# A change to a kernel

A Trainium2 kernel in raw Bass. Each change is traced through the code before it is run; then its result is given, and at the end why.

## The inputs

From the reference program:

~~~python
D_MODEL = 1024
BATCH = 1
SEQ = 256
DEPTH = 2
MIX_WIDTH = D_MODEL
N_MIXERS = 4
GROUP_WIDTH = MIX_WIDTH // N_MIXERS
BLOCK = 128
ROPE_THETA = 500000.0
NEG_INF = -1e30
EPS = 1e-6
DIFF_HEADS = 4
DIFF_DV = GROUP_WIDTH // DIFF_HEADS
DIFF_DK = DIFF_DV // 2
DIFF_ROPE = DIFF_DK // 4
MLA_HEADS = 4
MLA_NOPE = GROUP_WIDTH // MLA_HEADS
MLA_ROPE = MLA_NOPE // 2
MLA_V = GROUP_WIDTH // MLA_HEADS
MLA_Q_LORA = GROUP_WIDTH
MLA_KV_LORA = GROUP_WIDTH // 2
SGU_GROUPS = 4
SGU_CHUNK = 128
SGU_GROUP_DIM = GROUP_WIDTH // SGU_GROUPS
DIL_HEADS = 4
DIL_HD = GROUP_WIDTH // DIL_HEADS
DIL_ROPE = DIL_HD // 4
DIL_BRANCHES = ((128, 1), (512, 4), (2048, 16))
PEER_HEADS = 8
PEER_TOPK = 16
N_KEYS = 128
N_EXPERTS = N_KEYS * N_KEYS
PEER_DQ = 128
PEER_CHUNK = 128
A_QK = DIFF_HEADS * 2 * DIFF_DK
A_V = DIFF_HEADS * DIFF_DV
IN_WIDTH = sum(IN_SPLIT_SIZES)
kernel_name = 'hybrid_parallel_heads_peer'
_drawn_inputs = setup_inputs
def setup_inputs(seed: int = 0) -> dict:
    key = jax.random.key(seed)
    ks = jax.random.split(key, 24)
    def nrm(k, shape, scale):
        return jax.random.normal(k, shape, jnp.float32) * scale
    def gain(k, shape):
        return 1.0 + 0.02 * jax.random.normal(k, shape, jnp.float32)
    L = DEPTH
    return {
        'x': nrm(ks[0], (BATCH, SEQ, D_MODEL), 1.0),
        'w_in': nrm(ks[1], (L, D_MODEL, IN_WIDTH), D_MODEL ** -0.5),
        'w_out': nrm(ks[2], (L, MIX_WIDTH, D_MODEL), MIX_WIDTH ** -0.5),
        'norm_mix': gain(ks[3], (L, D_MODEL)),
        'norm_ffn': gain(ks[4], (L, D_MODEL)),
        'diff_lambda': nrm(ks[5], (L, 4, DIFF_DK), 0.1),
        'diff_head_norm': gain(ks[6], (L, A_V)),
        'mla_q_norm': gain(ks[7], (L, MLA_Q_LORA)),
        'mla_kv_norm': gain(ks[8], (L, MLA_KV_LORA)),
        'mla_w_uq': nrm(ks[9], (L, MLA_Q_LORA, MLA_HEADS * (MLA_NOPE + MLA_ROPE)), MLA_Q_LORA ** -0.5),
        'mla_w_ukv': nrm(ks[10], (L, MLA_KV_LORA, MLA_HEADS * (MLA_NOPE + MLA_V)), MLA_KV_LORA ** -0.5),
        'mla_out_norm': gain(ks[11], (L, GROUP_WIDTH)),
        'sgu_v_norm': gain(ks[12], (L, GROUP_WIDTH)),
        'sgu_w': nrm(ks[13], (L, SGU_GROUPS, SGU_CHUNK, SGU_CHUNK), SGU_CHUNK ** -0.5),
        'sgu_b': gain(ks[14], (L, SGU_GROUPS, SGU_CHUNK)),
        'sgu_out_norm': gain(ks[15], (L, GROUP_WIDTH)),
        'dil_out_norm': gain(ks[16], (L, GROUP_WIDTH)),
        'peer_w_q': nrm(ks[17], (L, D_MODEL, PEER_HEADS * PEER_DQ), D_MODEL ** -0.5),
        'peer_sub_keys': nrm(ks[18], (L, 2, N_KEYS, PEER_DQ // 2), (PEER_DQ // 2) ** -0.5),
        'peer_u': nrm(ks[19], (L, N_EXPERTS, D_MODEL), D_MODEL ** -0.5),
        'peer_v': nrm(ks[20], (L, N_EXPERTS, D_MODEL), PEER_HEADS ** -0.5),
        'final_norm': gain(ks[21], (D_MODEL,)),
    }
def setup_inputs(seed=0):
    import zlib
    import numpy as np
    out = dict(_drawn_inputs(seed))
    spreads = {}
    factors = {'diff_head_norm': 36.256,
     'mla_q_norm': 3.21,
     'mla_out_norm': 29.964,
     'sgu_v_norm': 100.371,
     'sgu_b': 72.81,
     'sgu_out_norm': 30.063,
     'dil_out_norm': 28.299,
     'final_norm': 20.578,
     'norm_ffn': 15.313}
    for name, (base, spread) in spreads.items():
        noise = np.random.default_rng([zlib.crc32(name.encode()), seed]).standard_normal(out[name].shape)
        drawn = base * np.exp(spread * noise) if base else spread * noise
        out[name] = __import__('jax').numpy.asarray(drawn.astype(out[name].dtype))
    for name, factor in factors.items():
        out[name] = (out[name] * factor).astype(out[name].dtype)
    return out
~~~

## The kernel

This version passes the check below. Parts that the changes do not touch are left out, as marked.

~~~python
import math
from contextlib import ExitStack
import numpy as np
import concourse.bass as bass
from concourse import mybir
def bass_hybrid_trunk_peer(
    nc: bass.Bass,
    x_in: bass.AP,
    w_in: bass.AP,
    w_out: bass.AP,
    w_q: bass.AP,
    columns: bass.AP,
# ... lines 13 to 27 left out
):
# ... lines 29 to 33 left out
    P = 128
    L = w_in.shape[0]
    D = x_in.shape[1]
    T = x_in.shape[0] // P
    S = x_in.shape[0]
    KC = D // P
    IN_W = w_in.shape[2]
    CH = 512
    EPS = 1e-6
    GROUP = D // 4
    Z_AQ, Z_AV, Z_CQ, Z_KPE, Z_U, Z_V, Z_DQ, Z_DV = 0, 512, 768, 1152, 1184, 1440, 1696, 2208
    C_MIX, C_QKV, C_OUT, C_SGUB, NCOL = 0, 8, 11, 19, 23
    R_SGU, R_LAM, NROW = 0, GROUP, GROUP + 128
    HEADS = 4
    MQ = 96
    PH, TOPK, NKEY = 8, 16, 128
    PICKS = PH * TOPK
    SLOTS = 8
    ROUNDS = PICKS // SLOTS
    NW = 8
    WC = IN_W // NW
    W_SLOTS = 2
# ... lines 56 to 61 left out
    LATE = ROUNDS - AHEAD
# ... lines 63 to 68 left out
    MIX_AT = {"diff": 0, "mla": GROUP, "dil": 3 * GROUP}
# ... lines 70 to 75 left out
    BETWEEN = {4: [("qkT", "diff")], 5: [("mq",), ("mkv",)]}
    def v_jobs(t):
        def of(g):
            return [("scores", g, n) for n in range(len(score_maps(g, t)))]
# ... lines 80 to 96 stand in the diff
    ctx = ExitStack()
    with ctx:
        def sb(name, shape, dt=fp32):
            return ctx.enter_context(nc.sbuf_tensor(name, shape, dt))
        x = sb("x", [P, T, D])
        wide = sb("wide", [P, T, D])
        hT = sb("hT", [P, KC, P])
        z = sb("z", [P, IN_W])
        ring = sb("ring", [P, W_SLOTS, KC, WC])
# ... lines 106 to 108 left out
        qT = {"diff": sb("qT_diff", [P, 2, P]), "dil": sb("qT_dil", [P, 2, P]), "mla": sb("qT_mla", [P, 4, P])}
        kT = {"diff": sb("kT_diff", [P, 2, S]), "dil": sb("kT_dil", [P, 2, S]), "mla": sb("kT_mla", [P, 4, S])}
# ... lines 111 to 119 left out
        col = sb("col", [P, NCOL])
# ... lines 121 to 125 left out
        id_sb = sb("id_sb", [P, P])
# ... lines 127 to 134 stand in the diff
        neg_max = {g: sb(f"neg_max_{g}", [P, MAPS[g]]) for g in GROUPS}
# ... lines 136 to 148 left out
        diag = sb("diag", [P, NPE, P])
# ... lines 150 to 155 stand in the diff
        probsT = z[:, 0:HEADS * T * P]
        ffn_gain = z[:, Z_V:Z_V + D]
# ... lines 158 to 175 left out
        v_bank = [ctx.enter_context(nc.psum_tensor(f"v_bank{i}", [P, CH], fp32)) for i in range(BANKS)]
        s_bank = [ctx.enter_context(nc.psum_tensor(f"s_bank{i}", [P, CH], fp32)) for i in range(BANKS)]
        pe_sum = [ctx.enter_context(nc.psum_tensor(f"pe_sum{i}", [P, CH], fp32)) for i in range(2)]
        const_loaded = ctx.enter_context(nc.semaphore("const_loaded"))
        id_loaded = ctx.enter_context(nc.semaphore("id_loaded"))
        x_loaded = [ctx.enter_context(nc.semaphore(f"x_loaded{i}")) for i in range(T)]
# ... lines 182 to 184 left out
        head_loaded = [ctx.enter_context(nc.semaphore(f"head_loaded{i}")) for i in range(W_SLOTS)]
# ... lines 186 to 194 left out
            def go(self, ins, s, n=1):
                ins.then_inc(s, n)
                self.value[id(s)] = self.value.get(id(s), 0) + n
            def link(self, ins, s):
                self.go(ins, s)
                self.eng.wait_ge(s, self.value[id(s)])
# ... lines 201 to 206 left out
        def head_chunk(sp, c, layer):
            one = slice(layer, layer + 1) if isinstance(layer, int) else bass.ds(layer, 1)
            src = w_in[one].rearrange("o (k p) n -> p (o k) n", p=P)[:, :, c * WC:(c + 1) * WC]
            sp.dma_start(ring[:, c, :, :], src).then_inc(head_loaded[c], 16)
        sets = [[], []]
        def steps_with(which_set):
            taken = sets[which_set]
            def sem(name):
                s = ctx.enter_context(nc.semaphore(f"{name}_{which_set}"))
                taken.append(s)
# ... lines 217 to 222 stand in the diff
            s_filled, s_emptied = sem("s_filled"), sem("s_emptied")
# ... lines 224 to 229 stand in the diff
            queries_turned = sem("queries_turned")
            mk_ready = sem("mk_ready")
            h_ready = sem("h_ready")
# ... lines 233 to 242 left out
            mix_done = sem("mix_done")
# ... lines 244 to 258 left out
            dots_gelud = sem("dots_gelud")
# ... lines 260 to 266 stand in the diff
                    one = slice(layer, layer + 1) if isinstance(layer, int) else bass.ds(layer, 1)
                    q_at, kk = slice(t * P, (t + 1) * P), keys(t)
                    mix = wide[:, t, :]
                def z_chunk(end):
# ... lines 271 to 284 stand in the diff
                    if not pre:
                        return
                    if not gat:
                        for c in range(1, W_SLOTS):
                            head_chunk(sp, c, 0)
# ... lines 290 to 315 stand in the diff
                    own = Counted(act)
                    taken_jobs = []
                    A = nc.scalar
                    def take(*job):
                        n = len(taken_jobs)
                        assert S_JOBS[n] == job, (S_JOBS[n], job)
                        taken_jobs.append(job)
                        act.wait_ge(s_filled, n + 1)
                        return s_bank[n % BANKS]
# ... lines 325 to 346 left out
                    if t == 0:
                        act.dma_start(col[:, :], columns[one].rearrange("o p n -> p (o n)")).then_inc(small_loaded, 16)
                        act.dma_start(row[:, :], rows[one].to_broadcast([P, NROW])).then_inc(small_loaded, 16)
                        act.dma_start(lay[:, :], layer_consts[one].rearrange("o p n -> p (o n)")).then_inc(small_loaded, 16)
                        act.dma_start(uq_sb[:, :, :], w_uq[one].rearrange("o (k p) n -> p (o k) n", p=P)).then_inc(small_loaded, 16)
                        act.dma_start(ukv_sb[:, :], w_ukv[one].rearrange("o p n -> p (o n)")).then_inc(small_loaded, 16)
                        act.dma_start(sgu_sb[:, :, :], sgu_wt[one].rearrange("o s g t -> s (o g) t")).then_inc(small_loaded, 16)
# ... lines 354 to 362 stand in the diff
                            for k in range(4 * j, 4 * j + 4):
                                ins = A.activation(hT[:, k, :], bank[:, k % 4 * P:(k % 4 + 1) * P], ACT.Copy,
# ... lines 365 to 375 stand in the diff
                    def exps(g):
                        act.wait_ge(masked, GROUPS.index(g) + 1)
                        s = unit_view(g)
                        for m in range(MAPS[g]):
                            own.go(A.activation(s[:, m, :], s[:, m, :], ACT.Exp, bias=neg_max[g][:, m:m + 1],
                                                accum_out=den[g][:, m:m + 1]), exped[g])
# ... lines 382 to 388 left out
                    def queries_keys(g):
                        bank = take("qkT", g)[:, :].rearrange("p (b q) -> p b q", b=4)
                        own.go(A.activation(qT[g][:, :, :], bank[:, 0:2, :], ACT.Copy), queries_turned)
                        own.go(A.activation(kT[g][:, :, q_at], bank[:, 2:4, :], ACT.Copy), s_emptied)
# ... lines 393 to 407 stand in the diff
                    square(z[:, Z_V:Z_V + GROUP], squares[:, 0:GROUP], 3)
                    own.go(A.activation(mq[:, :, :].rearrange("p h e -> p (h e)"), take("mq")[:, 0:HEADS * MQ], ACT.Copy), s_emptied)
                    bank = take("mkv")[:, :].rearrange("p (h e) -> p h e", h=HEADS)
# ... lines 411 to 428 stand in the diff
                    make_diags(1)
                    act.wait_ge(mix_done, 1)
                    for h in range(HEADS):
                        square(mix[:, 64 * h:64 * h + 64], scores[:, 0, 64 * h:64 * h + 64], 4 + h)
# ... lines 433 to 443 stand in the diff
                    make_diags(2)
                    by_half = key_scores.rearrange("p (h c) n -> p h c n", c=2)
                    for j in range(2):
                        bank = take("peerq", j)
                        own.go(A.activation(peer_qT[:, 4 * j:4 * j + 4, :], bank[:, :].rearrange("p (h q) -> p h q", h=4), ACT.Copy), s_emptied)
                        for c in range(2):
# ... lines 450 to 455 stand in the diff
                def tensor_program(pe):
                    summed = [0]
                    finite_cols = mask_sb[:, :, :].rearrange("p m k -> p (m k)")[:, 0:CH]
                    def sum_round(g):
                        for j, b in enumerate(PE_SLOTS):
                            pe.wait_ge(diag_made, g * NPE + (j + 1))
                            pe.wait_ge(row_loaded[b], (g_layer * (2 * T * ROUNDS) + g + (2 * gt + 1) * ROUNDS) * 16 + 16)
                            for c in range(2):
                                last = nc.tensor.matmul(pe_sum[c][:, :], diag[:, j, :], gathered[:, b, c * CH:(c + 1) * CH],
                                                        start=False, stop=False)
                            last.then_inc(pe_slots_free, 1)
                    def sum_rows(n):
                        if gat:
                            if not summed[0]:
                                for c in range(2):
                                    nc.tensor.matmul(pe_sum[c][:, :], zeros[:, :], finite_cols, start=True, stop=False)
                            rounds(pe, summed[0], n, sum_round)
                            summed[0] += n
                            if summed[0] == ROUNDS:
                                for c in range(2):
                                    nc.tensor.matmul(pe_sum[c][:, :], zeros[:, :], finite_cols, start=False, stop=True).then_inc(pe_summed, 1)
# ... lines 477 to 480 left out
                    def fill(side, *job):
                        n = counts[side]
                        jobs, emptied, bank = (V_JOBS, v_emptied, v_bank) if side == "v" else (S_JOBS, s_emptied, s_bank)
                        assert jobs[n] == job, (jobs[n], job)
                        counts[side] += 1
                        if n >= BANKS:
                            pe.wait_ge(emptied, n + 1 - BANKS)
                        return bank[n % BANKS]
                    def v_done(*job):
                        pe.wait_ge(v_emptied, V_AT[job] + 1)
                    def s_done(*job):
                        pe.wait_ge(s_emptied, S_AT[job] + 1)
                    def transposes(bank, blocks, rows_out=P):
# ... lines 494 to 508 stand in the diff
                        transposes(bank, [z[:, at + b * P:at + (b + 1) * P] for b in range(4)]).then_inc(s_filled, 1)
# ... lines 510 to 524 left out
                    def turn_and_weigh(g):
# ... lines 526 to 531 left out
                        for n in range(t + 1):
                            bank = fill("s", "turn", g, n)
                            transposes(bank, blocks[4 * n:4 * n + 4]).then_inc(s_filled, 1)
                        bank = fill("v", "pv", g)
                        s_done("turn", g, t)
                        if g != "mla":
                            pe.wait_ge(values_ready, 1 if g == "diff" else 2)
                        for h in range(HEADS):
                            for k in range(t + 1):
                                at = (h * (t + 1) + k) * P
# ... lines 542 to 556 stand in the diff
                            pe.wait_ge(latents_ready, 1)
                            transposes(fill("v", "cT"), [cn[:, j * P:(j + 1) * P] for j in range(3)]).then_inc(v_filled, 1)
# ... lines 559 to 562 left out
                            for j in range(2):
                                last = nc.tensor.matmul(bank[:, 0:HEADS * MQ], cT[:, j, :], uq_sb[:, j, :], start=(j == 0), stop=(j == 1))
                            last.then_inc(s_filled, 1)
# ... lines 566 to 573 stand in the diff
                    for j, src in enumerate((mq, mk)):
# ... lines 575 to 580 stand in the diff
                    if t == 0:
                        pe.wait_ge(sgu_masked, 1)
                    pe.wait_ge(gate_normed, 1)
                    for g in range(4):
                        last = nc.tensor.matmul(bank[:, 64 * g:64 * g + 64], sgu_sb[:, g, :],
                                                z[:, Z_V + 64 * g:Z_V + 64 * g + 64], start=True, stop=True)
# ... lines 587 to 592 stand in the diff
                        turn_wide("mixT", j)
                    for c in range(2):
# ... lines 595 to 598 left out
                        for k in range(KC):
                            last = nc.tensor.matmul(bank[:, :], hT[:, k, :], w_kept[:, c, k, :], start=(k == 0), stop=(k == KC - 1))
# ... lines 601 to 606 stand in the diff
                    for j in range(2):
                        bank = fill("s", "peerq", j)
# ... lines 609 to 611 left out
                        for i in range(4):
                            for k in range(KC):
                                last = nc.tensor.matmul(bank[:, i * P:(i + 1) * P], w_kept[:, 2 + j, k, i * P:(i + 1) * P], hT[:, k, :],
                                                        start=(k == 0), stop=(k == KC - 1))
                            if i == 3:
                                last.then_inc(s_filled, 1)
                            if j == 0 and i % 2:
                                sum_rows(1)
                        for c in range(2):
                            bank = fill("s", "keys", 2 * j + c)
                            s_done("peerq", j)
                            part = slice(64 * c, 64 * c + 64)
                            for i in range(4):
# ... lines 625 to 632 stand in the diff
                    taken_jobs = []
                    consumed = [0]
                    def take(*job):
                        n = len(taken_jobs)
                        assert V_JOBS[n] == job, (V_JOBS[n], job)
                        taken_jobs.append(job)
                        dve.wait_ge(v_filled, n + 1)
                        return v_bank[n % BANKS]
# ... lines 641 to 686 left out
                    def mean(name, at, n, src, width, s):
                        first = POWERS[name][0] + at
                        own.link(V.tensor_scalar(ms[:, first:first + n], src, 1.0 / width, EPS, ALU.mult, ALU.add), s)
                    def stat(name, at=0, n=1):
# ... lines 691 to 701 stand in the diff
                    if t == 0:
# ... lines 703 to 709 left out
                        own.link(V.tensor_tensor(lam[:, :], lam[:, :], lay[:, 0:1], ALU.add), vector_step)
# ... lines 711 to 717 stand in the diff
                    wait_rstd("latent")
                    own.link(V.tensor_scalar(cn[:, 0:256], z[:, Z_CQ:Z_CQ + 256], stat("latent"), None, ALU.mult), vector_step)
# ... lines 720 to 756 left out
                    if not gat:
# ... lines 758 to 764 stand in the diff
                    v = z[:, Z_V:Z_V + GROUP]
# ... lines 766 to 781 left out
                    consume(1)
# ... lines 783 to 789 stand in the diff
                    wait_rstd("mixed")
# ... lines 791 to 795 left out
                    for c in range(2):
                        if c:
                            consume(1)
                        bank = take("proj", c)
# ... lines 800 to 806 stand in the diff
                    wait_rstd("ffn")
# ... lines 808 to 876 left out
                def gpsimd_program(pool):
# ... lines 878 to 915 left out
                    def issue_ahead():
                        before = (LATE - 1 + ROUNDS) * SLOTS if gat else 0
                        used = ALL_SUMS if gat else 0
                        def ahead_round(g):
# ... lines 920 to 925 stand in the diff
                                pool.wait_ge(slots_free, ALL_SUMS - NDVE + DVE_SLOTS.index(b) + 1)
                            elif gat:
                                pool.wait_ge(pe_slots_free, ROUNDS * NPE + PE_SLOTS.index(b) + 1)
                            fetch(0, b, before + b, t, experts_u)
                        rounds(pool, 1, AHEAD - 1, ahead_round)
                        pool.wait_ge(experts_ready, 2)
# ... lines 932 to 938 stand in the diff
# ... lines 939 to 946 left out
                        own.link(G.tensor_tensor(high, part[2], part[3], ALU.add), done)
# ... lines 948 to 954 stand in the diff
                    if not gat:
                        pool.wait_ge(const_loaded, 3 * 16)
                    if t == 0:
                        pool.wait_ge(small_loaded, 7 * 16)
                        own.link(G.tensor_tensor(sgu_sb[:, :, :], sgu_sb[:, :, :], bc(tri_sb[:, :], 1, 4), ALU.mult), sgu_masked)
                    pool.wait_ge(s_emptied, S_AT["z", z_chunk(Z_AV)] + 1)
                    rotate(z[:, 0:512].rearrange("p (n e) -> p n e", e=32), 16, 4, 0, rotated["diff"])
                    issue_until(4)
# ... lines 963 to 968 stand in the diff
                    pool.wait_ge(mk_ready, 1)
                    own.link(G.tensor_copy(mk[:, :, 64:MQ], bc(z[:, Z_KPE:Z_KPE + 32], 1, HEADS)), rotated["mla"])
                    issue_until(8)
                    pool.wait_ge(s_emptied, S_AT["z", NW - 1] + 1)
                    rotate(z[:, Z_DQ:Z_DQ + 512].rearrange("p (n e) -> p n e", e=64), 8, 8, 4, rotated["dil"])
                    issue_until(13)
                    power("mixed")
# ... lines 976 to 979 left out
                with nc.Block() as block:
                    @block.sync
                    def _(sp):
# ... lines 983 to 996 left out
        with nc.Block() as block:
            @block.sync
            def _(sp):
                sp.dma_start(x[:, 0, :], x_in[0:P, :]).then_inc(x_loaded[0], 16)
                sp.dma_start(id_sb[:, :], identity).then_inc(id_loaded, 16)
                head_chunk(sp, 0, 0)
            @block.gpsimd
            def _(pool):
                nc.gpsimd.memset(zeros[:, :], 0.0).then_inc(const_made, 1)
                nc.gpsimd.memset(half_neg[:, :], -0.5).then_inc(const_made, 1)
# ... lines 1007 to 1009 left out
# ... lines 1010 to 1018 stand in the diff
# ... lines 1019 to 1021 left out
        with nc.Block() as block:
            @block.sync
            def _(sp):
                gain = final_gain.rearrange("(o n) -> o n", o=1).to_broadcast([P, D])
                sp.dma_start(z[:, 0:D], gain).then_inc(final_row, 16)
                for t in range(T):
                    sp.wait_ge(final_out, t + 1)
# ... lines 1029 to 1048 left out
    P, T = 128, seq // 128
# ... lines 1050 to 1053 left out
    for window, dil in ((128, 1), (512, 4), (2048, 16)):
# ... lines 1055 to 1074 left out
    A = np.asarray
    L, seq, D = w_in.shape[0], x.shape[1], x.shape[2]
# ... lines 1077 to 1106 left out
~~~

## The check

Each version is built for the chip and then run in the instruction-level simulator with its race detector on. The run must end, and the outputs must be finite and agree with the reference within bounds. A version can fail by a data race, a semaphore race, a deadlock, NaN or inf, wrong values, a read of memory that it has not written, or a refusal by the build. The simulator fills memory that was never written with NaN and refuses most reads of bytes that still belong to an earlier tile. The race detector takes semaphore waits and drains, with what follows from them, as order. Queue order serves between TensorE's matmuls and transposes, except in the row-tile case below; on another engine it does not order a compute instruction's write after an earlier compute instruction's read, whatever the distance. It also counts as data races, when nothing orders them, two engines on one PSUM bank and 32-partition quadrant, reads included; two matmuls from different row tiles of one tiling mode into one bank and quadrant; and two Pool instructions in which different Q7 cores both read or both write the same 16 partitions, the cores being counted from each operand's start partition. A wait on an engine's compute instruction covers its earlier compute instructions. Most reads of SBUF or PSUM bytes last written under another tensor's name are refused, padding included.

## Change 1, to the kernel above

~~~diff
--- before.py
+++ after.py
@@ -80,17 +80,23 @@
         jobs = [("cT",)] + of("diff") + of("dil") + [("pv", "diff")] + of("mla")
         jobs += [("pv", "dil"), ("sgu",), ("pv", "mla"), ("proj", 0), ("proj", 1)]
         return jobs
-    def s_jobs(t):
+    def s_jobs(t, both, z_kept):
         def turn(g):
             return [("turn", g, n) for n in range(t + 1)]
-        jobs = [("hT", 0), ("hT", 1)]
+        def more(*chunks):
+            return [("next z", c) for c in chunks] if both else []
+        jobs = [] if z_kept else [("hT", 0), ("hT", 1)]
         for c in range(NW):
             jobs += [("z", c)] + BETWEEN.get(c, [])
-        jobs += [("qkT", "dil")] + turn("diff")
-        jobs += [("mlaT", 0), ("mlaT", 1)] + turn("dil") + turn("mla")
-        jobs += [("mixT", 0), ("mixT", 1), ("h2T", 0), ("h2T", 1)]
+        if both:
+            jobs += [("next hT", 0), ("next hT", 1)]
+        jobs += [("qkT", "dil")] + more(0) + turn("diff")
+        jobs += [("mlaT", 0), ("mlaT", 1)] + more(1) + turn("dil") + turn("mla") + more(2, 3)
+        jobs += [("mixT", 0), ("mixT", 1)] + more(4) + [("h2T", 0), ("h2T", 1)]
         for j in range(2):
             jobs += [("peerq", j), ("keys", 2 * j), ("keys", 2 * j + 1)]
+            if j == 0:
+                jobs += more(*range(5, NW))
         return jobs
     POWERS = {"mix_in": (0, 1), "latent": (1, 2), "gate": (3, 1), "mixed": (4, 7), "ffn": (11, 1), "final": (12, 2)}
     POWER_AT = {name: n for n, name in enumerate(POWERS)}
@@ -127,8 +133,8 @@
         iota16 = sb("iota16", [P, TOPK])
         iota16_i = sb("iota16_i", [P, TOPK], mybir.dt.int32)
         half_neg = sb("half_neg", [P, 8])
-        ms = sb("ms", [P, 14])
-        rstd = sb("rstd", [P, 14])
+        ms = sb("ms", [P, 15])
+        rstd = sb("rstd", [P, 15])
         sumsq = sb("sumsq", [P, 16])
         signal = sb("signal", [P, 4])
         rot = sb("rot", [P, 4, 64])
@@ -150,6 +156,8 @@
         zeros = sb("zeros", [P, P])
         SPARE = SLOTS * D // (KC * WC)
         flat_gathered = gathered[:, :, :].rearrange("p b d -> p (b d)")
+        next_hT = wide[:, 1, :].rearrange("p (k q) -> p k q", k=KC)
+        z_next = ring[:, 0, :, :].rearrange("p k n -> p (k n)")
         spare = [flat_gathered[:, i * KC * WC:(i + 1) * KC * WC].rearrange("p (k n) -> p k n", k=KC) for i in range(SPARE)]
         squares = scores[:, 1, 0:D]
         score_of = {"diff": scores[:, 0, :], "dil": scores[:, 1, 0:D], "mla": scores[:, 1, D:2 * D]}
@@ -217,6 +225,8 @@
                 return s
             small_loaded = sem("small_loaded")
             ffn_loaded = sem("ffn_loaded")
+            next_loaded = [sem(f"next_loaded{i}") for i in range(NW)]
+            next_squared, next_ms, next_rstd, next_h = sem("next_squared"), sem("next_ms"), sem("next_rstd"), sem("next_h")
             chunk_loaded = [sem(f"chunk_loaded{i}") for i in range(W_SLOTS)]
             kept_loaded = [sem(f"kept_loaded{i}") for i in range(4)]
             v_filled, v_emptied = sem("v_filled"), sem("v_emptied")
@@ -224,6 +234,7 @@
             squared = sem("squared")
             ms_ready = sem("ms_ready")
             rstd_ready = sem("rstd_ready")
+            scalar_step = sem("scalar_step")
             vector_step = sem("vector_step")
             gpsimd_step = sem("gpsimd_step")
             values_ready = sem("values_ready")
@@ -260,7 +271,8 @@
             def step(pre, gat, nxt):
                 layer, t = pre if pre else (None, None)
                 g_layer, gt = gat if gat else (None, None)
-                V_JOBS, S_JOBS = (v_jobs(t), s_jobs(t)) if pre else ([], [])
+                both, z_kept = gat is None, pre == (0, 1)
+                V_JOBS, S_JOBS = (v_jobs(t), s_jobs(t, both, z_kept)) if pre else ([], [])
                 V_AT = {job: n for n, job in enumerate(V_JOBS)}
                 S_AT = {job: n for n, job in enumerate(S_JOBS)}
                 if pre:
@@ -271,14 +283,24 @@
                     return (end - 1) // WC
                 def unit_view(g):
                     return score_of[g][:, 0:MAPS[g] * kk].rearrange("p (m k) -> p m k", m=MAPS[g])
+                def power_at(name):
+                    return POWER_AT[name] - (1 if z_kept else 0)
+                def squares_by(n):
+                    return n + (0 if z_kept else 1)
                 def chunk_place(c):
                     if c < W_SLOTS:
-                        return ring[:, c, :, :], head_loaded[c], (layer * T + (t + 1)) * 16, None
-                    n = W_SLOTS + (0 if gat else SPARE)
+                        steps = 1 if both else layer * T + t
+                        return ring[:, c, :, :], head_loaded[c], steps * 16, None
+                    n = W_SLOTS + (SPARE if both else 0)
                     if c % n >= W_SLOTS:
                         i = c % n - W_SLOTS
                         return spare[i], spare_loaded[i], 16 * (c // n + 1), (c - n if c >= n else None)
                     return ring[:, c % n, :, :], chunk_loaded[c % n], 16 * (c // n), c - n
+                def next_place(c):
+                    places = [ring[:, 1, :, :]] + spare
+                    i, before = c % len(places), c - len(places)
+                    last = max(k for k in range(NW) if k % (W_SLOTS + SPARE) == i + 1)
+                    return places[i], next_loaded[c], S_AT["next z", before] if before >= 0 else S_AT["z", last]
                 def sync_program(sp):
                     for s in sets[1 - which_set]:
                         nc.sync.sem_clear(s)
@@ -290,26 +312,37 @@
                         sp.dma_start(mask_sb[:, :, :], masks).then_inc(const_loaded, 16)
                         sp.dma_start(rope_sb[:, :, :, :], rope).then_inc(const_loaded, 16)
                         sp.dma_start(tri_sb[:, :], triangle).then_inc(const_loaded, 16)
-                    for c in range(W_SLOTS, NW):
-                        src = w_in[one].rearrange("o (k p) n -> p (o k) n", p=P)[:, :, c * WC:(c + 1) * WC]
+                        for i in range(1, T):
+                            sp.dma_start(x[:, i, :], x_in[i * P:(i + 1) * P, :]).then_inc(x_loaded[i], 16)
+                    def w_in_chunk(c):
+                        return w_in[one].rearrange("o (k p) n -> p (o k) n", p=P)[:, :, c * WC:(c + 1) * WC]
+                    def next_chunk(c):
+                        dst, loaded, last = next_place(c)
+                        sp.wait_ge(s_filled, last + 1)
+                        sp.dma_start(dst, w_in_chunk(c)).then_inc(loaded, 16)
+                    for c in range(NW if z_kept else W_SLOTS, NW):
+                        src = w_in_chunk(c)
                         dst, loaded, _, last = chunk_place(c)
                         if last is not None:
                             sp.wait_ge(s_filled, S_AT["z", last] + 1)
                         sp.dma_start(dst, src).then_inc(loaded, 16)
-                    if not gat:
-                        for i in range(1, T):
-                            sp.dma_start(x[:, i, :], x_in[i * P:(i + 1) * P, :]).then_inc(x_loaded[i], 16)
                     if t == 0:
                         for c in range(4):
                             w = (w_out if c < 2 else w_q)[one].rearrange("o (k p) n -> p (o k) n", p=P)
                             sp.dma_start(w_kept[:, c, :, :], w[:, :, c % 2 * CH:(c % 2 + 1) * CH]).then_inc(kept_loaded[c], 16)
-                    if not gat:
+                    if both:
+                        for c in range(6):
+                            next_chunk(c)
+                    sp.wait_ge(mix_done, 1)
+                    sp.dma_start(ffn_gain, ffn_gains[one].to_broadcast([P, D])).then_inc(ffn_loaded, 16)
+                    if both:
+                        for c in range(6, NW):
+                            next_chunk(c)
                         for i in range(1, T):
                             sp.wait_ge(x_loaded[i], 16)
-                        sp.wait_ge(const_loaded, 3 * 16)
-                    sp.wait_ge(mix_done, 1)
-                    sp.dma_start(ffn_gain, ffn_gains[one].to_broadcast([P, D])).then_inc(ffn_loaded, 16)
-                    if nxt:
+                    elif nxt:
+                        if z_kept:
+                            sp.wait_ge(s_emptied, S_AT["z", NW - 1] + 1)
                         for c in range(W_SLOTS):
                             head_chunk(sp, c, nxt[0])
                 def scalar_program(act):
@@ -354,9 +387,10 @@
                         act.dma_start(keys_sb[:, :], keys_t[one].rearrange("o p n -> p (o n)")).then_inc(small_loaded, 16)
                     def square(src, junk, at):
                         own.link(A.activation(junk, src, ACT.Square, accum_out=sumsq[:, at:at + 1]), squared)
-                    if not gat:
+                    if both:
                         act.wait_ge(x_loaded[0], 16)
-                    square(x[:, t, :], squares, 0)
+                    if not z_kept:
+                        square(x[:, t, :], squares, 0)
                     def turned_wide(name, gains):
                         for j in range(2):
                             bank = take(name, j)
@@ -365,11 +399,13 @@
                                                    scale=col[:, gains + k:gains + k + 1])
                                 if k % 4 == 3:
                                     own.go(ins, s_emptied)
-                    act.wait_ge(rstd_ready, POWER_AT["mix_in"] + 1)
-                    own.go(A.activation(wide[:, t, :], x[:, t, :], ACT.Copy, scale=rstd[:, 0:1]), h_ready)
+                    if not z_kept:
+                        act.wait_ge(rstd_ready, power_at("mix_in") + 1)
+                        own.go(A.activation(wide[:, t, :], x[:, t, :], ACT.Copy, scale=rstd[:, 0:1]), h_ready)
                     if t == 0:
                         act.wait_ge(small_loaded, 7 * 16)
-                    turned_wide("hT", C_MIX)
+                    if not z_kept:
+                        turned_wide("hT", C_MIX)
                     if t == 0:
                         act.wait_ge(lam_summed, 1)
                         own.go(A.activation(lam_exp[:, :], lam_sum[:, :], ACT.Exp), lam_exped)
@@ -393,15 +429,25 @@
                     def empty_z_until(end):
                         for c in range(emptied_z[0], z_chunk(end) + 1):
                             bank = take("z", c)
-                            own.go(A.activation(z[:, c * WC:(c + 1) * WC], bank[:, 0:WC], ACT.Copy), s_emptied)
+                            own.go(A.activation(z[:, c * WC:(c + 1) * WC], z_next[:, c * WC:(c + 1) * WC] if z_kept else bank[:, 0:WC],
+                                                ACT.Copy), s_emptied)
                         emptied_z[0] = z_chunk(end) + 1
                         act.wait_ge(s_emptied, S_AT["z", z_chunk(end)] + 1)
+                    def empty_next(*chunks):
+                        if both:
+                            for c in chunks:
+                                bank = take("next z", c)
+                                own.go(A.activation(z_next[:, c * WC:(c + 1) * WC], bank[:, 0:WC], ACT.Copy), s_emptied)
                     emptied_z = [0]
                     empty_z_until(Z_KPE)
                     square(z[:, Z_CQ:Z_CQ + 256], cn[:, 0:256], 1)
                     square(z[:, Z_CQ + 256:Z_CQ + 384], cn[:, 256:384], 2)
                     own.go(A.activation(values["diff"][:, t, :], z[:, Z_AV:Z_AV + GROUP], ACT.Copy), values_ready)
                     empty_z_until(5 * WC)
+                    if both:
+                        act.wait_ge(x_loaded[1], 16)
+                        own.go(A.activation(squares, x[:, 1, :], ACT.Square, accum_out=sumsq[:, 14:15]), next_squared)
+                        act.wait_ge(next_squared, 1)
                     queries_keys("diff")
                     empty_z_until(6 * WC)
                     own.link(A.activation(z[:, Z_U:Z_U + 512], z[:, Z_U:Z_U + 512], ACT.Gelu_apprx_tanh), gated)
@@ -411,18 +457,28 @@
                     own.go(A.activation(mk[:, :, 0:64], bank[:, :, 0:64], ACT.Copy), mk_ready)
                     own.go(A.activation(values["mla"][:, t, :].rearrange("p (h e) -> p h e", h=HEADS), bank[:, :, 64:128], ACT.Copy), s_emptied)
                     exps("diff")
+                    if both:
+                        act.wait_ge(next_rstd, 1)
+                        own.go(A.activation(wide[:, 1, :], x[:, 1, :], ACT.Copy, scale=rstd[:, 14:15]), next_h)
                     empty_z_until(IN_W)
+                    if both:
+                        banks = [take("next hT", j) for j in range(2)]
+                        for k in range(KC):
+                            own.go(A.activation(next_hT[:, k, :], banks[k // 4][:, k % 4 * P:(k % 4 + 1) * P], ACT.Copy,
+                                                scale=col[:, C_MIX + k:C_MIX + k + 1]), s_emptied if k % 4 == 3 else scalar_step)
                     own.go(A.activation(values["dil"][:, t, :], z[:, Z_DV:Z_DV + GROUP], ACT.Copy), values_ready)
                     gelu_dots()
                     make_diags(1)
                     queries_keys("dil")
                     exps("dil")
+                    empty_next(0)
                     turned("diff")
                     make_diags(1)
                     for j, dst in enumerate((qT["mla"][0:MQ, :, :], kT["mla"][0:MQ, :, q_at])):
                         bank = take("mlaT", j)[0:MQ, :].rearrange("p (b q) -> p b q", b=4)
                         own.go(A.activation(dst, bank, ACT.Copy), s_emptied)
                     exps("mla")
+                    empty_next(1)
                     turned("dil")
                     make_diags(1)
                     turned("mla")
@@ -433,11 +489,13 @@
                     for n in range(1, 4):
                         square(mix[:, GROUP * n:GROUP * (n + 1)], scores[:, 0, GROUP * n:GROUP * (n + 1)], 7 + n)
                     make_diags(1)
+                    empty_next(2, 3)
                     turned_wide("mixT", C_OUT)
                     make_diags(2)
                     act.wait_ge(x_ready, 1)
                     square(x[:, t, :], scores[:, 0, 0:D], 11)
                     make_diags(1)
+                    empty_next(4)
                     for j in range(2):
                         bank = take("h2T", j)
                         own.go(A.activation(hT[:, 4 * j:4 * j + 4, :], bank[:, :].rearrange("p (k q) -> p k q", k=4), ACT.Copy), s_emptied)
@@ -450,6 +508,7 @@
                             bank = take("keys", 2 * j + c)
                             own.go(A.activation(by_half[:, 4 * j:4 * j + 4, c, :], bank[:, :].rearrange("p (h n) -> p h n", h=4), ACT.Copy), s_emptied)
                         if j == 0:
+                            empty_next(*range(5, NW))
                             make_diags(ROUNDS - made[0])
                     act.wait_ge(shifted, 1)
                     own.go(A.activation(gate[:, t, :, :], gate[:, t, :, :], ACT.Exp), gates_exped)
@@ -494,15 +553,16 @@
                         for n, b in enumerate(blocks):
                             last = nc.tensor.transpose(bank[0:rows_out, n * P:(n + 1) * P], b, id_sb[:, :])
                         return last
-                    def turn_wide(name, j):
+                    def turn_wide(name, j, tile=t):
                         bank = fill("s", name, j)
-                        transposes(bank, [wide[:, t, k * P:(k + 1) * P] for k in range(4 * j, 4 * j + 4)])\
+                        transposes(bank, [wide[:, tile, k * P:(k + 1) * P] for k in range(4 * j, 4 * j + 4)])\
                             .then_inc(s_filled, 1)
                     if not gat:
                         pe.wait_ge(id_loaded, 16)
-                    pe.wait_ge(h_ready, 1)
-                    for j in range(2):
-                        turn_wide("hT", j)
+                    if not z_kept:
+                        pe.wait_ge(h_ready, 1)
+                        for j in range(2):
+                            turn_wide("hT", j)
                     def turn_heads(g, at):
                         pe.wait_ge(rotated[g], 1)
                         bank = fill("s", "qkT", g)
@@ -542,15 +602,28 @@
                                 last = nc.tensor.matmul(bank[:, 64 * h:64 * h + 64], probsT[:, at:at + P],
                                                         values[g][:, k, 64 * h:64 * h + 64], start=(k == 0), stop=(k == t))
                         last.then_inc(v_filled, 1)
+                    def z_chunk_of(bank, chunk, left):
+                        for k in range(KC):
+                            last = nc.tensor.matmul(bank[:, 0:WC], left[:, k, :], chunk[:, k, :], start=(k == 0), stop=(k == KC - 1))
+                        last.then_inc(s_filled, 1)
+                    def next_z(*chunks):
+                        if both:
+                            for c in chunks:
+                                chunk, loaded, _ = next_place(c)
+                                pe.wait_ge(loaded, 16)
+                                bank = fill("s", "next z", c)
+                                s_done("next hT", 1)
+                                z_chunk_of(bank, chunk, next_hT)
                     for c in range(NW):
-                        chunk, loaded, value, _ = chunk_place(c)
-                        pe.wait_ge(loaded, value)
-                        bank = fill("s", "z", c)
-                        s_done("hT", 1)
-                        for k in range(KC):
-                            last = nc.tensor.matmul(bank[:, 0:WC], hT[:, k, :], chunk[:, k, :],
-                                                    start=(k == 0), stop=(k == KC - 1))
-                        last.then_inc(s_filled, 1)
+                        if z_kept:
+                            fill("s", "z", c)
+                            nc.tensor.sem_inc(s_filled, 1)
+                        else:
+                            chunk, loaded, value, _ = chunk_place(c)
+                            pe.wait_ge(loaded, value)
+                            bank = fill("s", "z", c)
+                            s_done("hT", 1)
+                            z_chunk_of(bank, chunk, hT)
                         if c == 4:
                             turn_heads("diff", Z_AQ)
                         elif c == 5:
@@ -566,8 +639,13 @@
                             bank = fill("s", "mkv")
                             nc.tensor.matmul(bank[:, :], cT[:, 2, :], ukv_sb[:, :], start=True, stop=True).then_inc(s_filled, 1)
                             score("diff")
+                    if both:
+                        pe.wait_ge(next_h, 1)
+                        for j in range(2):
+                            turn_wide("next hT", j, 1)
                     turn_heads("dil", Z_DQ)
                     score("dil")
+                    next_z(0)
                     sum_rows(1)
                     turn_and_weigh("diff")
                     pe.wait_ge(rotated["mla"], 1)
@@ -575,6 +653,7 @@
                         bank = fill("s", "mlaT", j)
                         transposes(bank, [src[:, h, :] for h in range(HEADS)], rows_out=MQ).then_inc(s_filled, 1)
                     score("mla")
+                    next_z(1)
                     sum_rows(1)
                     turn_and_weigh("dil")
                     bank = fill("v", "sgu")
@@ -587,6 +666,7 @@
                     last.then_inc(v_filled, 1)
                     sum_rows(1)
                     turn_and_weigh("mla")
+                    next_z(2, 3)
                     sum_rows(2)
                     pe.wait_ge(mix_ready, 1)
                     for j in range(2):
@@ -601,6 +681,7 @@
                         last.then_inc(v_filled, 1)
                         sum_rows(1)
                     sum_rows(1)
+                    next_z(4)
                     pe.wait_ge(h2_ready, 1)
                     for j in range(2):
                         turn_wide("h2T", j)
@@ -625,8 +706,10 @@
                                 last = nc.tensor.matmul(bank[:, i * P:(i + 1) * P], peer_qT[part, 4 * j + i, :], keys_sb[part, :],
                                                         start=True, stop=True)
                             last.then_inc(s_filled, 1)
-                        if gat and j == 0:
-                            sum_rows(ROUNDS - summed[0])
+                        if j == 0:
+                            next_z(*range(5, NW))
+                            if gat:
+                                sum_rows(ROUNDS - summed[0])
                 def vector_program(dve):
                     own = Counted(dve)
                     V = nc.vector
@@ -691,11 +774,12 @@
                         first = POWERS[name][0] + at
                         return rstd[:, first:first + n]
                     def wait_rstd(name):
-                        dve.wait_ge(rstd_ready, POWER_AT[name] + 1)
+                        dve.wait_ge(rstd_ready, power_at(name) + 1)
                     if gat:
                         dots_of(g_layer, gt)(AHEAD, range(FIRST_ROWS))
-                    dve.wait_ge(squared, 1)
-                    mean("mix_in", 0, 1, sumsq[:, 0:1], D, ms_ready)
+                    if not z_kept:
+                        dve.wait_ge(squared, squares_by(0))
+                        mean("mix_in", 0, 1, sumsq[:, 0:1], D, ms_ready)
                     if gat:
                         dots_of(g_layer, gt)(AHEAD, range(FIRST_ROWS, SLOTS))
                         consumed[0] = 1
@@ -711,7 +795,7 @@
                     def empty_with_gain(bank, dst, gains, n):
                         own.link(V.tensor_tensor(dst, bank[:, 0:n * P].rearrange("p (k q) -> p k q", k=n), bc(gains, 2, P), ALU.mult), v_emptied)
                     consume(2)
-                    dve.wait_ge(squared, 3)
+                    dve.wait_ge(squared, squares_by(2))
                     mean("latent", 0, 1, sumsq[:, 1:2], 256, vector_step)
                     mean("latent", 1, 1, sumsq[:, 2:3], 128, ms_ready)
                     consume(1)
@@ -758,7 +842,10 @@
                         dve.wait_ge(const_loaded, 3 * 16)
                     mask("diff")
                     consume(1)
-                    dve.wait_ge(squared, 4)
+                    if both:
+                        dve.wait_ge(next_squared, 1)
+                        own.link(V.tensor_scalar(ms[:, 14:15], sumsq[:, 14:15], 1.0 / D, EPS, ALU.mult, ALU.add), next_ms)
+                    dve.wait_ge(squared, squares_by(3))
                     mean("gate", 0, 1, sumsq[:, 3:4], GROUP, ms_ready)
                     consume(1)
                     wait_rstd("gate")
@@ -783,7 +870,7 @@
                     normalise("mla")
                     weighed("mla")
                     own.link(V.tensor_copy(signal[:, 1:2], sumsq[:, 0:1]), mix_done)
-                    dve.wait_ge(squared, 11)
+                    dve.wait_ge(squared, squares_by(10))
                     mean("mixed", 0, 4, sumsq[:, 4:8], 64, vector_step)
                     mean("mixed", 4, 3, sumsq[:, 8:11], GROUP, ms_ready)
                     consume(1)
@@ -800,7 +887,7 @@
                         part = x[:, t, c * CH:(c + 1) * CH]
                         own.link(V.tensor_tensor(part, part, bank[:, :], ALU.add), v_emptied)
                     own.link(V.tensor_copy(signal[:, 2:3], sumsq[:, 0:1]), x_ready)
-                    dve.wait_ge(squared, 12)
+                    dve.wait_ge(squared, squares_by(11))
                     dve.wait_ge(ffn_loaded, 16)
                     mean("ffn", 0, 1, sumsq[:, 11:12], D, ms_ready)
                     consume(1)
@@ -920,6 +1007,8 @@
                             for b in range(SLOTS):
                                 pool.wait_ge(slots_free, g * SLOTS + (used - SLOTS + b + 1))
                                 fetch(g, b, g * SLOTS + (before + b), t, experts_u)
+                        if both:
+                            pool.wait_ge(s_filled, S_AT["next z", NW - 1] + 1)
                         pool.wait_ge(experts_ready, 1)
                         for b in range(SLOTS):
                             if gat and b in DVE_SLOTS:
@@ -932,7 +1021,7 @@
                         rounds(pool, AHEAD, 1, ahead_round)
                     def power(name):
                         first, n = POWERS[name]
-                        pool.wait_ge(ms_ready, POWER_AT[name] + 1)
+                        pool.wait_ge(ms_ready, power_at(name) + 1)
                         own.link(G.tensor_tensor(rstd[:, first:first + n], ms[:, first:first + n], half_neg[:, 0:n], ALU.pow), rstd_ready)
                     def rotate(view, n, half, at, done):
                         cos = bc(rope_sb[:, 0, t, at:at + half], 1, n)
@@ -948,7 +1037,8 @@
                         pool.wait_ge(gpsimd_step, own.value[id(gpsimd_step)])
                     if gat:
                         late_dots_round(AHEAD + 1, range(FIRST_ROWS))
-                    power("mix_in")
+                    if not z_kept:
+                        power("mix_in")
                     if gat:
                         late_dots_round(AHEAD + 1, range(FIRST_ROWS, SLOTS))
                         issued[0] = 2
@@ -963,6 +1053,9 @@
                     power("latent")
                     rotate(z[:, Z_KPE:Z_KPE + 32].rearrange("p (n e) -> p n e", n=1), 1, 16, 12, gpsimd_step)
                     issue_until(7)
+                    if both:
+                        pool.wait_ge(next_ms, 1)
+                        own.link(G.tensor_tensor(rstd[:, 14:15], ms[:, 14:15], half_neg[:, 0:1], ALU.pow), next_rstd)
                     power("gate")
                     pool.wait_ge(s_emptied, S_AT["mq",] + 1)
                     rotate(mq[:, :, 64:MQ], HEADS, 16, 12, gpsimd_step)
@@ -1010,9 +1103,12 @@
                 pool.wait_ge(const_made, 4)
         even, odd = steps_with(0), steps_with(1)
         even((0, 0), None, (0, 1))
-        with nc.Fori(0, L - 1) as layer:
-            odd((layer, 1), (layer, 0), (layer + 1, 0))
-            even((layer + 1, 0), (layer, 1), (layer + 1, 1))
+        odd((0, 1), (0, 0), (1, 0))
+        even((1, 0), (0, 1), (1, 1))
+        if L > 2:
+            with nc.Fori(1, L - 1) as layer:
+                odd((layer, 1), (layer, 0), (layer + 1, 0))
+                even((layer + 1, 0), (layer, 1), (layer + 1, 1))
         odd((L - 1, 1), (L - 1, 0), None)
         even(None, (L - 1, 1), None)
         final_sum, final_row = ctx.enter_context(nc.semaphore("final_sum")), ctx.enter_context(nc.semaphore("final_row"))
~~~

### Trace

1. Hunks in order.
- s_jobs: gains `both`, `z_kept`; drops hT jobs when kept; adds "next hT" and "next z" jobs on s_bank.
- ms, rstd: 14 to 15 columns.
- `next_hT` aliases wide[:,1,:]; `z_next` aliases ring slot 0.
- New semaphores next_loaded[8], next_squared, next_ms, next_rstd, next_h, scalar_step, per set.
- `both` holds for step (0,0), `z_kept` for step (0,1); power_at, squares_by, head_loaded counts, next_place.
- sync: x[1] load earlier; next chunks; `sp.wait_ge(const_loaded, 3 * 16)` removed; new s_emptied wait.
- scalar: mix_in work skipped when kept; z copied from z_next; next square, h, hT, empty_next.
- tensor: next hT transposes, next_z; `sem_inc(s_filled, 1)` when kept.
- vector, gpsimd: renumbered waits, column 14 statistics, a pool wait on "next z" 7.
- Driver: steps unrolled; with L = 2 no Fori.

2. Shapes. Z_DV + 256 gives IN_W = 2464, WC = 308. z_next is KC·WC = 2464 wide, equal to IN_W. SPARE = 8192 // 2464 = 3. Added space is 8 bytes a partition. New semaphores: 13 × 2 = 26; the total cannot be formed from the printed lines.

3. Job numbers in step (0,0): hT 0-1, z0-z4 2-6, qkT diff 7, z5 8, mq 9, mkv 10, z6 11, z7 12, next hT 13-14, qkT dil 15, next z0 16, turn diff 17, mlaT 18-19, next z1 20, turn dil 21, turn mla 22, next z2-3 23-24, mixT 25-26, next z4 27, h2T 28-29, peerq0 30, keys 31-32, next z5-7 33-35. The `fill` and `take` calls on tensor and scalar follow this order. Taking both next hT banks together needs BANKS ≥ 2; six banks beside two pe_sum banks allow 3, and the value is left out.

4. Chunk places in (0,0), n = 5: z0 ring0, z1 ring1, z2-4 spare0-2, z5 ring0, z6 ring1, z7 spare0. next_place: places are ring1, spare0-2. `last` for i = 0..3 is 6, 7, 3, 4, the last readers of those places. For c = 4..7 the DMA waits on "next z" c-4. Each overwrite therefore follows the matmul that last read the place. z_next writes start after take of job 16, later than z5's matmuls that read ring0. Closed.

5. Can the sync order deadlock? next chunks 0-5 wait on s_filled up to job 20, which depends on chunks 0 and 1 only. The mix_done wait follows, and mix_done needs tensor work up to turn mla, before next_z(2, 3). Chunks 6 and 7 wait on jobs 23 and 24, whose chunks were issued earlier. Pool's issue_ahead waits for job 35 before fetching into gathered, which holds the spares, and job 35 needs nothing from issue_ahead. No cycle.

6. head_loaded. In (0,0), `elif nxt` skips head chunks, so the value stays 16. (0,1) loads for (1,0), giving 32, and steps = 1·2+0 = 2 matches. (1,0) loads again, giving 48, and (1,1) has steps = 3. In (0,1) the load into ring0 waits s_emptied for z7, the last copy out of z_next. Counts agree.

7. Column 14 chain. Scalar square into `squares` (scores[:,1,0:D]) waits on itself; its earlier writer, square 0, was linked. Dil scores land there after qkT dil, later than that wait through s_emptied. Vector waits next_squared, pool waits next_ms, scalar waits next_rstd. Vector's next_ms comes before mean("gate") and pool's power("gate") after next_rstd. Scalar's exps("diff") needs only mask("diff"), which precedes next_ms. Ordered, no cycle.

8. wide[:,1,:]. Scalar writes h there and increments next_h. Tensor waits next_h and transposes it. Scalar takes both banks first, then overwrites wide[:,1] with next_hT, so all eight transposes have completed. next_z waits `s_done("next hT", 1)`, which covers the earlier copies. Whether left-out views alias wide[:,1] in step (0,0) cannot be seen.

9. Renumbering in (0,1). Squares skip index 0, so squares_by(2) = 2, (3) = 3, (10) = 10, (11) = 11. power_at drops by one on vector and pool alike. `signal` copies read sumsq[:,0:1], written in step (0,0). Consistent.

10. `nc.tensor.sem_inc(s_filled, 1)` in (0,1). Jobs are z0-z4 0-4, qkT diff 5, z5 6, mq 7, mkv 8, z6 9, z7 10. The Trainium skill, "PSUM — Partial Sum Buffer", states that a semaphore update run on the sequencer waits only for earlier instructions to be dispatched, not completed. Can such an increment overtake a matmul's increment?
- z0-z4: no engine increment on s_filled is in flight.
- z5 (n = 6): it follows turn_heads("diff"), whose transposes increment to 6 on completion. `fill` waits s_emptied ≥ 7 − BANKS. That covers job 5 only with BANKS = 1, and step 3 needs at least 2. With 3 the wait is for 4, job z3. The sem_inc can fire while the transposes run, s_filled reaches 6, and scalar's `take("qkT", "diff")` with `act.wait_ge(s_filled, 6)` passes early. Two different increments can meet that wait.
- z6 (n = 9): it follows the mkv matmul and score("diff"). The wait is s_emptied ≥ 7 (or 8). The mkv increment may still be pending unless a wait inside the left-out score lines covers it.
The first case needs no unseen line. Between `transposes(...).then_inc(s_filled, 1)` and the next trip's sem_inc only the fill wait stands.

11. How it surfaces. If the sem_inc lands first, scalar reads s_bank while tensor writes it, a PSUM conflict. If the transposes land first, the wait at 6 is still ambiguous between an unordered sequencer increment and an engine increment. The ambiguity exists on every schedule, and the bank conflict follows from it.

12. Removed wait on const_loaded by sync. Vector and pool still wait 3·16 in step (0,0). The x_loaded[1] wait remains on sync and is added on scalar. Nothing is lost. The z writes in (0,1) follow the block boundary, after ffn_gain's readers in (0,0).

13. Weighing. Step (0,0) traces clean in steps 3-8. The first fault is in step (0,1): the sequencer increment for z5 is unordered with the qkT transposes' increment on s_filled. A semaphore race at the wait for 6 ranks first, and the PSUM data race it permits ranks second. The forecast is failure by a semaphore race.

Verdict before the run: it fails with a semaphore race (chance of passing: 17 in 100).

### Result

The version failed with a semaphore race.

~~~text
SemaphoreRace: Activation (I-1862) waits for semaphore $206 s_filled_1 >= 6, which can be met by PE (I-2220) (incremented it to 6) and also by PE (I-2222) (incremented it to 7): on hardware the wait may pass after either.
~~~

## Trying a fix

Step 10 of the trace found this fault. PE (I-2220) is the "qkT", "diff" transposes' increment to 6, and PE (I-2222) is the `nc.tensor.sem_inc(s_filled, 1)` for z5. The repair can hold each such increment until earlier jobs' increments land; z6 after "mkv" needs the same.

~~~diff
--- before.py
+++ after.py
@@ -618,4 +618,6 @@
                         if z_kept:
                             fill("s", "z", c)
+                            if c:
+                                pe.wait_ge(s_filled, S_AT["z", c])
                             nc.tensor.sem_inc(s_filled, 1)
                         else:
~~~

Before z5 the tensor queue now waits for s_filled 6, and before z6 for 9, so each bare increment follows all increments counted by scalar's earlier waits. The awaited increments are already issued ahead of the wait, so it adds no cycle, and no count or space changes. The trace of step (0,1) stopped at this fault, so the chief risk is a second fault it hid, such as one in left-out lines. Chance of passing: 76 in 100.

The patched version passed the check.

The run confirms that the wait before z5's bare increment removes the race at 6, with no second fault; it was not run on a chip. The patch cures the fault but gives up the sequencer's run-ahead past the transposes. Its waits at z1-z4 and z7 add nothing: only bare increments directly precede them. Calling z6 a place that "needs the same" guesses at left-out score lines. The forecast's "The trace of step (0,1) stopped at this fault" is wrong: steps 6, 9 and 12 trace more of it.

## Why change 1 failed

The rule comes from the Trainium skill, "PSUM — Partial Sum Buffer": a semaphore update run on the sequencer waits for dispatch of earlier instructions, not for their completion. Before the change, every printed increment of `s_filled` rode on a matmul or transpose, and these complete in program order. A chip could be harmed too, by that page: if the bare increment lands first, ScalarE can read the bank while TensorE writes it, a PSUM collision with wrong data (not run).

The trace in hindsight. Step 10 decided it, and its count of 6 for the qkT transposes and 7 for z5 holds. The job numbers 0-35 and 0-10, 7 − BANKS and the head_loaded values 16, 32, 48 recount correctly. Step 3 rested on the left-out BANKS, step 8 on unseen aliases of wide[:,1], and the z6 case of step 10 on the left-out score lines. The patched version leaves the step (0,0) work of steps 3-8 as it was, so its pass closes the doubts of steps 3 and 8 for the simulator only. The PSUM conflict of step 11 goes with the early increment. The z6 case is closed by the wait for 9, whether or not the left-out lines already closed it.

To carry over. When a change skips a producer's work but keeps its count with a bare `sem_inc`, check whether an engine-attached increment on the same semaphore can still be in flight. If so, and if nothing orders the bare increment after the consumer's wait for that count, the wait value is ambiguous. The bare increment can then be held until the earlier count has landed or until the consumer has passed its wait, or the skipped jobs can have their own counter.
